# A change to a kernel

A Trainium2 kernel in raw Bass. Each change is traced through the code before it is run; then its result is given, and at the end why.

## The inputs

From the reference program:

~~~python
D_MODEL = 1024
BATCH = 1
SEQ = 256
DEPTH = 2
CTX_LEN = 256
GRID_W = 64
N_MIXERS = 2
EXPAND = 2
D_INNER = EXPAND * D_MODEL
MLSTM_HEADS = 4
MLSTM_HEAD_DIM = D_INNER // MLSTM_HEADS
CHUNK = 64
CONV_K = 3
FOURIER_GROUPS = 8
FOURIER_GROUP_DIM = D_INNER // FOURIER_GROUPS
N_MLSTM_LAYERS = (DEPTH + 1) // 2
N_FOURIER_LAYERS = DEPTH // 2
LAST_MLSTM = ((DEPTH - 1) // N_MIXERS) * N_MIXERS
EPS = 1e-6
H = MLSTM_HEADS
DH = MLSTM_HEAD_DIM
N_EVEN = (DEPTH + 1) // 2
N_ODD = DEPTH // 2
D_A = D_MODEL // 2
A_CONV = 3
D_B = D_MODEL // 2
POOL_WINDOWS = (2, 4, 8, 16)
POOL_GROUPS = len(POOL_WINDOWS)
POOL_GC = D_B // POOL_GROUPS
EV_IN = 3 * D_A + D_B
EV_MIX = D_A + D_B
D_C = D_MODEL // 2
HEAD_DIM = 64
H_C = D_C // HEAD_DIM
Q_BLOCK = 128
D_D = D_MODEL // 2
D_CONV = 31
OD_IN = 3 * D_C + H_C + 2 * D_D
OD_MIX = D_C + D_D
D_FF = int(math.ceil((8 * D_MODEL / 3) / 256) * 256)
ALPHA = (2.0 * DEPTH) ** 0.25
BETA = (8.0 * DEPTH) ** -0.25
LN_EPS = 1e-5
def setup_inputs(seed=0):
    out = dict(first_inputs(seed))
    for name, value in second_inputs(seed + 1).items():
        if name != "x":
            out[name + "_2"] = value
    return out
def setup_inputs(seed=0):
    import zlib
    import numpy as np
    out = dict(_drawn_inputs(seed))
    spreads = {}
    factors = {'m_conv_b': 2.893,
     'm_b_i': 21.848,
     'od_forget_b_2': 39.488,
     'od_dw_b_2': 8.0,
     'od_cn_g_2': 6.015,
     'od_cn_b_2': 21.749}
    for name, (base, spread) in spreads.items():
        noise = np.random.default_rng([zlib.crc32(name.encode()), seed]).standard_normal(out[name].shape)
        drawn = base * np.exp(spread * noise) if base else spread * noise
        out[name] = __import__('jax').numpy.asarray(drawn.astype(out[name].dtype))
    for name, factor in factors.items():
        out[name] = (out[name] * factor).astype(out[name].dtype)
    return out
~~~

## The kernel

This version passes the check below. Parts that the changes do not touch are left out, as marked.

~~~python
from contextlib import ExitStack
import numpy as np
import concourse.bass as bass
from concourse import mybir
F32 = mybir.dt.float32
F32R = mybir.dt.float32r
ALU = mybir.AluOpType
ACT = mybir.ActivationFunctionType
AX = mybir.AxisListType
P = 128
D = 1024
KD = D // P
SEQ = 256
CTX = 256
TOK = CTX + SEQ
E = 2048
KE = E // P
HEADS = 4
DH = E // HEADS
HC = DH // P
# ... lines 21 to 40 left out
UNROLL = 4
# ... lines 42 to 44 left out
N_ADA0, N_XM, N_QK, N_OZ, N_ADA1, N_MOUT = 8, 8, 8, 16, 16, 8
# ... lines 46 to 50 left out
for _name, _n in (("xm", N_XM), ("qk", N_QK), ("oz", N_OZ), ("mout", N_MOUT),
# ... lines 52 to 58 left out
ODIN_BLOCKS = (0, 1, 2, 3, 4, 6, 5, 7, 8, 9)
def block_of(q):
    if STARTS["oz"] <= q < STARTS["mout"]:
        t = q - STARTS["oz"]
        q = STARTS["oz"] + 2 * (t // 4) + t % 2 + N_OZ // 2 * (t % 4 // 2)
# ... lines 64 to 97 left out
def since(kind, name):
    total = 0
    for other, (n, centred, split, keep) in NORMS.items():
# ... lines 101 to 103 left out
        total += {"mean": centred, "centred": centred * n, "var": 1, "root": 1, "hi": split * n,
# ... lines 105 to 109 left out
    def step(self, ins):
        ins.then_inc(self.sem, 1)
        self.n += 1
# ... lines 113 to 120 left out
def program(nc, w_in, x_in, ctx_in, vec_in, vec2_in, cst_in, dft_in, fsel_in, row_in, out):
    with ExitStack() as ctx:
        sems = {}
        def S(name):
            if name not in sems:
                sems[name] = ctx.enter_context(nc.semaphore(name))
            return sems[name]
        def tensors(stack):
            return lambda name, shape, dtype=F32: stack.enter_context(nc.sbuf_tensor(name, list(shape), dtype))
# ... lines 130 to 141 left out
        ones_h = sb("ones_h", (P, P))
        ones = sb("ones", (P, P))
        modl = sb("modl", (P, 6 * KD, 2))
        scl = sb("scl", (P, 3 * KD))
        eps = sb("eps", (P, 2))
        rstd = sb("rstd", (P, TOK))
        warm = sb("warm", (P, 1))
        def one_place(name, shape, *others):
            out = []
            for n, (nm, sh, dt) in enumerate((*others, (name, shape, F32))):
                stack = first if n == len(others) else ExitStack()
                out.append(tensors(stack)(nm, sh, dt))
                if stack is not first:
                    stack.close()
            return out
        first = ExitStack()
        sa = tensors(first)
        both_stack = ExitStack()
        h = tensors(both_stack)("h", (P, 2, 2, KD, SEQ), F32R)
        both_stack.close()
        hc, hl = h[:, 0], h[:, 1]
        head_hi, room = one_place("room", (P, KE, CTX), ("head_hi", (P, KE * CTX), F32R))
        sa("hl_room", (P, KE, SEQ))
        xsplit, y_hi, o_sb = one_place("o_sb", (P, KE, SEQ), ("xsplit", (P, 2, HC, TOK), F32R),
                                       ("y_hi", (P, KE, SEQ), F32R))
        ada_room, head_lo, wexp2 = one_place("wexp", (P, 2, 2, 4, SEQ), ("ada_room", (P, KE, SEQ), F32),
                                             ("head_lo", (P, KE * SEQ), F32R))
        y_rest, V = one_place("V", (P, HC + KE, TOK), ("y_rest", (P, HC + KE, TOK), F32R))
# ... lines 170 to 176 stand in the diff
        def head_parts(a, tail):
            x2 = a[:, 0:HC * TOK].rearrange("p (k j) -> p k j", j=TOK)
            q = a[:, HC * TOK:HC * (TOK + QG)].rearrange("p (k j) -> p k j", j=QG)
            r = a[:, HC * (TOK + QG):HC * (TOK + QG) + (HC - 1) * SEQ].rearrange("p (k j) -> p k j", j=SEQ)
            return x2, q, [r[:, k, :] for k in range(HC - 1)] + [tail]
        (x2_hi, q_hi, r_hi), (x2_lo, q_lo, r_lo) = head_parts(head_hi, tail_hi), head_parts(head_lo, tail_lo[:, :])
        def conv_parts(hd):
            return (x2_hi, x2_lo) if hd % 2 else (xsplit[:, 0], xsplit[:, 1])
        gcol = sa("gcol", (P, 2, 4, HEADS))
        fold = sa("fold", (P, 32))
        gate_fold = sa("gate_fold", (P, 16))
        wexp = [wexp2[:, b] for b in range(2)]
        def ada_home(n):
            if n < 4:
                flat = (o_sb, ada_room)[n // 2][:, 8 * (n % 2):8 * (n % 2) + 8, :]
            elif n < 7:
                flat = V[:, 4 * (n - 2):4 * (n - 2) + 4, :]
            else:
                flat = xconv[:, KD:KD + 4, :]
            return flat.rearrange("p a b -> p (a b)")
        gates = V[:, KE + 2, :]
        em = [V[:, KE + 2 + n, :].rearrange("p (d j) -> p d j", d=2) for n in range(2)]
        z_sb = [V[:, KE + n, :].rearrange("p (b j) -> p b j", b=2) for n in range(2)]
        def y_lo(c):
            return y_rest[:, HC * (c // HC) + c % HC // 2, (c % 2) * SEQ:(c % 2 + 1) * SEQ]
        scores = xconv[:, :, 0:CTX].rearrange("p (h t) j -> p h t j", h=HEADS)
        def work(n):
            return room[:, 4 * n:4 * n + 4, :]
# ... lines 205 to 246 left out
        ps = ctx.enter_context(nc.psum_tensor("ps", [P, 8, 512], F32))
# ... lines 248 to 277 left out
        def _(sp):
# ... lines 279 to 282 left out
            def load_ada(a):
# ... lines 284 to 288 left out
                at = a if a < N_ADA0 else a + STARTS["mout"]
                sp.dma_start(ada_home(n), w_in[at]).then_inc(ada_loaded[n], 16)
# ... lines 291 to 329 left out
        def _(pe):
            mm = nc.tensor.matmul
# ... lines 332 to 336 left out
            def walk(n, q0, body):
                for t in range(min(n, UNROLL)):
                    slot(q0, body, t, t)
                at = UNROLL
                if n // UNROLL > 2:
# ... lines 342 to 344 left out
                    at = n // UNROLL * UNROLL
                for t in range(at, n):
                    slot(q0, body, t, t)
            def triple(dst, w, x, start, stop):
                (w_h, w_l), (x_h, x_l) = w, x
                mm(dst, w_h, x_h, start=start, stop=False, skip_group_check=True)
                mm(dst, w_h, x_l, start=False, stop=False, skip_group_check=True)
                return mm(dst, w_l, x_h, start=False, stop=stop, skip_group_check=True)
# ... lines 353 to 365 left out
            def column_sum(dst, weight, src, n, ready, done, before=0):
                for k in range(n):
                    if ready is not None:
                        pe.wait_ge(ready, before + k + 1)
                    last = mm(dst, weight, src(k), start=(k == 0), stop=(k == n - 1))
                last.then_inc(done, 1)
            pe.wait_ge(S("silc_ready"), 1)
            def ada_rows(a):
# ... lines 374 to 377 left out
                at, count = (a - N_ADA0, N_ADA1) if late else (a, N_ADA0)
                for j in range(2):
                    for g in range(4):
                        last = mm(ps[32 * g:32 * g + 32, 5 + late, 0:SEQ],
                                  silc[:, 4 * j + g, 30 - 2 * at:62 - 2 * at], w[:, 4 * j + g, :],
                                  start=(at == 0 and j == 0), stop=(at == count - 1 and j == 1),
                                  skip_group_check=True)
                last.then_inc(S("ada_done"), 1)
            def ada_turn(late):
# ... lines 387 to 390 left out
                for b in range(2):
                    col = (4 * N_ADA0 if late else 0) + n * b
                    last = mm(ps[:, 4, col:col + n], arow[:, b * P:(b + 1) * P], fold[:, 0:n],
                              start=True, stop=True)
                last.then_inc(S("ada_turned"), 1)
            for a in range(N_ADA0):
                ada_rows(a)
                if a == 2:
                    pe.wait_ge(S("ones_ready"), 3)
                    column_sum(ps[:, 7, :], ones_d[:, :], lambda k: V[:, k, :], KD, S("squares_0"),
# ... lines 401 to 459 left out
            def query_gates(hd):
# ... lines 461 to 463 left out
                for e in range(HC):
                    last = mm(ps[32 * e:32 * e + 32, 2, :], vcol("gate_w", (HC * hd + e) * 16, 32),
                              V[:, HC * hd + e, :], start=True, stop=True, skip_group_check=True)
                last.then_inc(S("query_gates_done"), 1)
            def queries_to_tokens(hd):
                pe.wait_ge(S("lo_ready"), 2 * (STARTS["qk"] + 2 * hd + 1) + 2)
                pe.wait_ge(S("query_gates_moved"), hd + 1)
                for d in range(HC):
                    mm(ps[:, 3 + d, SEQ:QG], rstd[:, d * P:(d + 1) * P], fold[:, 0:16],
                       start=True, stop=False, skip_group_check=True)
# ... lines 474 to 494 left out
            def gates_of(hd):
                for d in range(HC):
                    mm(ps[32 * d:32 * d + 32, 7, :], conv_gates[:, d, :, :], xconv[:, HC * hd + d, :],
                       start=(hd == 0), stop=False, skip_group_check=True)
                for e in range(HC):
                    g = (e + 1) % HC
                    n = 32 if g else 16
                    last = mm(ps[32 * g:32 * g + n, 7, :], vcol("gate_w", (2 * KE + HC * hd + e) * 16, n),
                              V[:, HC + HC * hd + e, :], start=False, stop=(hd == HEADS - 1), skip_group_check=True)
# ... lines 504 to 523 left out
            for g in range(4):
                last = mm(ps[0:4, g, :], gate_fold[:, 4 * g:4 * g + 4], gates, start=True, stop=True)
# ... lines 526 to 536 left out
            def mout_half(t, half):
                c = 2 * t + half
                if t == 0 and half == 0:
                    pe.wait_ge(S("oz_moved"), N_OZ)
# ... lines 541 to 543 left out
                for m in range(KD):
                    last = triple(acc[:, m, :], [w[:, t % 2, half, m * P:(m + 1) * P] for w in deep_tiles],
                                  (y_hi[:, c, :], y_lo(c)), c == 0 and m % 2 == 0, half == 1)
                    if t == N_MOUT - 1 and half == 1 and m in (1, 3, 5):
                        last.then_inc(S("bank_summed"), 1)
                last.then_inc(S("slot_done") if half else S("half_used"), 1)
            def halves(a, z):
                for n in range(a, z):
                    if n < 2 * N_OZ:
                        oz_half(n // 2, n % 2)
                    else:
                        mout_half((n - 2 * N_OZ) // 2, n % 2)
            def columns():
                pe.wait_ge(S("g_ready"), 1)
                pe.wait_ge(S("scores_moved"), HEADS)
                for d in range(2):
                    for t in range(4):
                        last = nc.tensor.transpose(ps[:, 4, (d * 4 + t) * 4:(d * 4 + t) * 4 + 4],
                                                   grow(d)[:, 0, t // 2, (t % 2) * P:(t % 2 + 1) * P],
                                                   ident[0:HEADS, 0:HEADS])
                last.then_inc(S("gcol_done"), 1)
            def spread(hd):
                if hd:
                    pe.wait_ge(S("diag_ready"), hd)
                    pe.wait_ge(S("wexp_ready"), hd)
                else:
                    pe.wait_ge(S("floor_ready"), 1)
                sel = cc("select", hd * P, (hd + 1) * P)
                mm(ps[:, 0, :], sel, room[:, 4:6, :], start=True, stop=True)
                mm(ps[:, 1, :], sel, room[:, 6:8, :], start=True, stop=True).then_inc(S("spread_done"), 1)
            def denominators(hd):
# ... lines 575 to 582 stand in the diff
                    pe.wait_ge(S("gcol_ready"), 1)
                if hd:
                    pe.wait_ge(S("heads_moved"), hd)
                for e in range(HC):
                    for t in range(4):
                        last = mm(ps[:, (4 if hd < HEADS - 1 else 0) + e // 2, (e % 2) * SEQ:(e % 2 + 1) * SEQ],
                                  V[:, HC * hd + t, e * P:(e + 1) * P], scores[:, hd, t, :],
                                  start=(t == 0), stop=(t == 3))
                last.then_inc(S("values_done"), 1)
            def head_mean(hd):
                pe.wait_ge(S("heads_moved"), hd + 1)
                if hd:
                    pe.wait_ge(S("head_root"), hd)
                column_sum(ps[:, 3, 0:SEQ], ones_h[:, :], lambda k: work(2 * (hd % 2))[:, k, :], HC, None,
# ... lines 597 to 604 stand in the diff
            spread(0)
            halves(8, 11)
# ... lines 607 to 613 stand in the diff
                halves(at + 3, at + 4)
# ... lines 615 to 621 stand in the diff
                               S("norm_mean"), since("in", name))
                column_sum(var_ps, weight[:, :], lambda k: sqs[:, k, :], n, S("norm_squares"),
                           S("norm_var"), since("squares", name))
            def grouped_sum(src, ready, before, part):
                for j in range(2):
                    for g in range(4):
                        pe.wait_ge(ready, before + 4 * j + g + 1)
                        last = mm(ps[32 * g:32 * g + 32, 2, part * SEQ:(part + 1) * SEQ], ones_d[:, 0:32],
                                  src[:, 4 * j + g, :], start=(j == 0), stop=(j == 1), skip_group_check=True)
                last.then_inc(S("norm_part"), 1)
            def fold_groups(name, part, dst, done):
                pe.wait_ge(S("ones_ready"), 4)
                pe.wait_ge(S("norm_part_moved"), since("part", name) + NORMS[name][1] * part + 1)
                mm(dst, ones[:, :], gate[:, part, :], start=True, stop=True).then_inc(done, 1)
            def centring(name):
                grouped_sum(X, S("norm_in"), since("in", name), 0)
                fold_groups(name, 0, raw_mean, S("norm_mean"))
            def raw_project(n, name, norm, moved, before=0, last_slot=None, cols=SEQ + 2):
                def body(t, u, s, half):
                    fixed = isinstance(t, int)
                    bank = PAIRS[3 if fixed and t == N_FFI - 1 else u]
                    if half == 0:
                        if not fixed or t >= 4:
                            pe.wait_ge(moved, t + (before - 3 + 2 * (fixed and t == N_FFI - 1)))
                        if fixed and t == 1:
                            grouped_sum(sq, S("norm_squares"), since("squares", norm), 1)
                        if fixed and t == 3:
                            pe.wait_ge(S("norm_root"), since("root", norm) + 1)
# ... lines 650 to 692 left out
            def pool_map():
                pe.wait_ge(S("evin_moved"), N_EVIN - 2)
                for g in range(KH):
                    pe.wait_ge(S("pooled_ready"), g + 1)
                    last = mm(ps[:, 4 + g // 2, (g % 2) * SEQ:(g % 2 + 1) * SEQ], pool_w[:, g, :], h2[:, g, :],
# ... lines 698 to 708 left out
            def forget():
                pe.wait_ge(S("norm_out"), since("out", "ffn0") + KD)
                for k in range(KD):
                    last = mm(ps[0:FH, 4, 0:SEQ], forget_w[:, k, :], X[:, k, :], start=(k == 0),
# ... lines 713 to 732 left out
            def logits(hd):
# ... lines 734 to 736 left out
                for t in range(2):
                    n, at = P * (t + 1), t * SEQ
                    mm(ps[:, bank, at:at + n], U[:, hd, t * P:(t + 1) * P], U[:, FH + hd, 0:n],
                       start=True, stop=False, skip_group_check=True)
                    last = mm(ps[:, bank, at + n - P:at + n], ident, cc("mask_b"), start=False, stop=True,
                              skip_group_check=True)
# ... lines 743 to 752 left out
            def attend(hd):
# ... lines 754 to 759 left out
                at = SEQ * b
                mm(ps[:, c % 2, at:at + SEQ], vtok[:, 0, c * P:(c + 1) * P], probT[:, b, 0, :],
                   start=True, stop=False, skip_group_check=True)
                mm(ps[:, c % 2, at + P:at + SEQ], vtok[:, 1, c * P:(c + 1) * P], probT[:, b, 1, P:SEQ],
                   start=False, stop=True, skip_group_check=True).then_inc(S("attn_done"), 1)
# ... lines 765 to 782 left out
            def mixed_slot(t):
                def body(t, u, s, half):
                    c = (KH + 2 * t + half) % (2 * KH)
                    if t == 0 and half == 1:
# ... lines 787 to 790 left out
                        column_sum(conv_mean, ones_h[:, :], lambda k: acc31[:, k, :], KH, S("norm_in"),
# ... lines 792 to 808 left out
            column_sum(conv_var, ones_h[:, :], lambda k: sq[:, k, :], KH, S("norm_squares"),
# ... lines 810 to 815 left out
        def _(act):
            do = nc.scalar.activation
            chain = Chain(act, S("act_order"))
            def hi(q, i=0, per=0, halves=(0, 1)):
# ... lines 820 to 822 left out
                for half in halves:
# ... lines 824 to 826 left out
                    do(w_hi[:, q % 2, part], ring[:, q % RING, part], ACT.Copy).then_inc(S("hi_ready"), 1)
            def load_root():
                chain.join()
                chain.step(do(warm[:, :], eps[:, 0:1], ACT.Sqrt))
            def units(n, name, body=None):
# ... lines 832 to 841 left out
                at = UNROLL
                if n // UNROLL > 2:
# ... lines 844 to 846 left out
                    at = (n // UNROLL - 1) * UNROLL
                for t in range(at, n):
# ... lines 849 to 855 left out
            do(silc[:, :, 30:32], vcol("c", 0, 2 * KD).rearrange("p (k t) -> p k t", t=2), ACT.Silu)\
                .then_inc(S("silc_ready"), 1)
            def move_rows(late):
# ... lines 859 to 861 left out
                do(arow[:, :], ps[:, 5 + late, 0:SEQ], ACT.Copy).then_inc(S("ada_moved"), 1)
# ... lines 863 to 869 left out
            do(rstd[:, :], ps[:, 7, :], ACT.Sqrt, bias=eps[:, 0:1]).then_inc(S("root_0"), 1)
# ... lines 871 to 873 left out
            for k in range(KD):
                if k == 4:
                    hi(STARTS["xm"] + 1)
                for t, col, dst in ((0, 1, hc), (1, 0, hl)):
                    act.wait_ge(S("rooted_0"), 2 * t + k // 4 + 1)
                    do(dst[:, 0, k, :], V[:, k, t * CTX:t * CTX + SEQ], ACT.Identity,
                       bias=modl[:, k, col:col + 1], scale=scl[:, t * KD + k:t * KD + k + 1])\
# ... lines 881 to 883 left out
            def move_xm(i, u):
                act.wait_ge(S("slot_done"), i * 2 + (STARTS["xm"] + u + 1))
                for b in range(2):
                    do(V[:, i * 4 + (HC + 2 * u + b), :], ps[:, 2 * u + b, :], ACT.Copy)\
# ... lines 888 to 898 left out
            def round_head(hd):
# ... lines 900 to 903 left out
                for k in range(HC):
                    act.wait_ge(S("xconv_ready"), HC * hd + k + 1)
                    do(conv_parts(hd)[0][:, k, :], xconv[:, HC * hd + k, :], ACT.Copy).then_inc(S("xc_rounded"), 1)
# ... lines 907 to 919 left out
            for hd in range(HEADS):
# ... lines 921 to 925 left out
                for e in range(HC):
                    act.wait_ge(S("queries_turned"), 4 * hd + e + 1)
                    do(V[:, HC * hd + e, :], ps[:, TQ_BANKS[e], :], ACT.Copy).then_inc(S("queries_turned_moved"), 1)
                for e in range(HC):
                    act.wait_ge(S("keys_turned"), 4 * hd + e + 1)
                    ins = do(head_tiles[0][:, 1, e, :], ps[:, TK_BANKS[e], :], ACT.Copy)
                    if e % 2:
                        ins.then_inc(S("hi_ready"), 1)
                do(q_hi[:, :, SEQ:], key_gate_weights(hd), ACT.Copy, scale=DH ** -0.5)\
                    .then_inc(S("key_gates_rounded"), 1)
                act.wait_ge(S("query_gates_done"), hd + 1)
                do(rstd[:, :], ps[:, 2, :], ACT.Copy).then_inc(S("query_gates_moved"), 1)
                for b in range(2):
# ... lines 939 to 942 left out
                    do(q_hi[:, 2 * b:2 * b + 2, 0:SEQ], ps[:, b, :].rearrange("p (e j) -> p e j", e=2), ACT.Copy,
                       scale=DH ** -0.5).then_inc(S("qk_rounded"), 1)
# ... lines 945 to 949 left out
                for d in range(HC):
# ... lines 951 to 954 left out
                    do(r_hi[d], ps[:, 3 + d, 0:SEQ], ACT.Copy).then_inc(S("qk_rounded"), 1)
                if hd == HEADS - 1:
                    hi(STARTS["qk"] + 2 * hd + 3)
                for t in range(4):
                    act.wait_ge(S("v_turned"), 4 * hd + t + 1)
                    do(V[:, HC * hd + t, :], ps[:, t, :], ACT.Copy).then_inc(S("v_moved"), 1)
            def softplus_of_minus(x, t, ready, done):
# ... lines 962 to 964 left out
                chain.step(do(t, t, ACT.Exp, scale=-1.0))
                chain.join()
                do(t, t, ACT.Ln, bias=1.0).then_inc(done, 1)
# ... lines 968 to 977 left out
            def next_slot(t):
                hi(STARTS["oz"] + t + 2)
                if t < N_OZ:
                    move_oz(t)
            def weigh(hd):
                w = wexp[hd % 2]
                act.wait_ge(S("spread_done"), hd + 1)
                if hd >= 2:
                    act.wait_ge(S("probs_ready"), hd - 1)
                else:
                    act.wait_ge(S("gcol_ready"), 1)
                    act.wait_ge(S("wexp_clear"), 4)
                chain.step(do(em[hd % 2], ps[:, 1, :].rearrange("p (d j) -> p d j", d=2), ACT.Copy))
                act.wait_ge(S("diag_ready"), hd + 1)
                for d, t, lo, hi in ((0, 0, 0, SEQ), (0, 1, 0, SEQ), (0, 2, P, SEQ),
                                     (1, 0, 0, SEQ), (1, 1, 0, SEQ), (1, 3, 0, P)):
                    chain.step(do(w[:, d, t, lo:hi], ps[:, 0, d * SEQ + lo:d * SEQ + hi], ACT.Exp,
                                  bias=gcol[:, d, t, hd:hd + 1]))
                for n, (d, t, lo) in enumerate(((0, 2, 0), (0, 3, P), (1, 2, 0), (1, 3, P))):
                    last = do(w[:, d, t, lo:lo + P], w[:, d, t, lo:lo + P], ACT.Exp)
                    if n < 3:
                        chain.step(last)
                last.then_inc(S("wexp_ready"), 1)
            def move_values(hd):
                act.wait_ge(S("values_done"), hd + 1)
                if hd >= 2:
                    act.wait_ge(S("y_ready"), hd - 1)
                at = 4 if hd < HEADS - 1 else 0
                do(work(2 * (hd % 2)), ps[:, at:at + 2, :].rearrange("p b (c j) -> p (b c) j", c=2), ACT.Copy)\
                    .then_inc(S("heads_moved"), 1)
            def squares(hd):
                act.wait_ge(S("head_centred"), hd + 1)
# ... lines 1010 to 1020 stand in the diff
                do(y_hi[:, HC * hd:HC * hd + HC, :], work(2 * (hd % 2)), ACT.Copy).then_inc(S("y_rounded"), 1)
            for t in range(3):
                next_slot(t)
            act.wait_ge(S("m_ready"), 1)
            do(grow(3)[:, 0], grow(3)[:, 0], ACT.Exp, scale=-1.0).then_inc(S("floor_ready"), 1)
            next_slot(3)
# ... lines 1027 to 1033 stand in the diff
                move_values(n)
                if n:
# ... lines 1036 to 1043 stand in the diff
                   ACT.Copy).then_inc(S("shift_hi"), 1)
            for t in range(N_OZ + 2, N_OZ + N_MOUT - 1):
                next_slot(t)
            act.wait_ge(S("y_ready"), HEADS)
            round_shift(modl[:, 3 * KD:4 * KD, 0])
            load_root()
            hi(STARTS["fin"] + 1, halves=(0,))
            def norm(name, bias, n=KD, src=X, centred=True, split=True, keep=True):
                for k in range(n):
                    kind = "centred" if centred else "in"
                    act.wait_ge(S(f"norm_{kind}"), since(kind, name) + k + 1)
                    do(sq[:, k, :], src[:, k, :], ACT.Square).then_inc(S("norm_squares"), 1)
                act.wait_ge(S("norm_var"), since("var", name) + 1)
                e = 1 if centred else 0
                do(rstd[:, 0:SEQ], var_ps, ACT.Sqrt, bias=eps[:, e:e + 1]).then_inc(S("norm_root"), 1)
                def shift(dst, k, done):
                    act.wait_ge(S("norm_scaled"), since("scaled", name) + k + 1)
                    if bias is None:
                        do(dst[:, k, :], sq[:, k, :], ACT.Copy).then_inc(done, 1)
                    else:
                        do(dst[:, k, :], sq[:, k, :], ACT.Identity, bias=bias(k)).then_inc(done, 1)
                if split:
                    for k in range(n):
                        shift(x_hi, k, S("norm_hi"))
                if keep:
                    for k in range(n):
                        shift(X, k, S("norm_out"))
            def split_raw(name, stage, gain):
                centred = NORMS[name][1]
                if centred:
                    hi(STARTS[stage] + 1, halves=(1,))
                    act.wait_ge(S("norm_part"), since("part", name) + 1)
                    do(gate[:, 0, :], ps[:, 2, 0:SEQ], ACT.Copy).then_inc(S("norm_part_moved"), 1)
                kind = "centred" if centred else "in"
                for k in range(KD):
                    act.wait_ge(S(f"norm_{kind}"), since(kind, name) + k + 1)
                    do(x_hi[:, k, :], X[:, k, :], ACT.Copy, scale=gain(k)).then_inc(S("norm_hi"), 1)
                    do(sq[:, k, :], X[:, k, :], ACT.Square).then_inc(S("norm_squares"), 1)
                if not centred:
                    hi(STARTS[stage] + 1, halves=(1,))
                act.wait_ge(S("norm_part"), since("part", name) + centred + 1)
                do(gate[:, 1, :], ps[:, 2, SEQ:2 * SEQ], ACT.Copy).then_inc(S("norm_part_moved"), 1)
            def raw_root(name):
                act.wait_ge(S("norm_var"), since("var", name) + 1)
                e = 1 if NORMS[name][1] else 0
                do(rstd[:, 0:SEQ], raw_var, ACT.Sqrt, bias=eps[:, e:e + 1]).then_inc(S("norm_root"), 1)
            split_raw("rms1", "fin", lambda k: scl[:, 2 * KD + k:2 * KD + k + 1])
            def move_fin(t, u):
# ... lines 1092 to 1098 left out
                for b in range(2):
                    if t < 8:
                        last = do(g_hi[:, 2 * t + b, :], product[t % 2][:, b, :], ACT.Identity,
                                  bias=shift_of[:, u, b:b + 1])
                    else:
                        last = do(zf[:, 2 * (t - 8) + b, :], product[t % 2][:, b, :], ACT.Silu,
                                  bias=shift_of[:, u, b:b + 1])
# ... lines 1106 to 1108 left out
            for t in range(N_FIN):
                hi(STARTS["fin"] + t + 2)
                move_fin(t, t % 4)
                if t == 9:
                    act.wait_ge(S("dft_ready"), 16)
                    do(dft_parts[0], dft[:, :, :], ACT.Copy).then_inc(S("dft_rounded"), 1)
            for g in range(GROUPS):
                if g >= 2:
                    act.wait_ge(S("f_done"), g - 1)
                for n in range(2):
                    act.wait_ge(S("pq_done"), 2 * g + n + 1)
                    do(pq[0][:, g % 2, n, :], ps[:, 2 * (g % 2) + n, 0:DFT_C], ACT.Copy).then_inc(S("pq_rounded"), 1)
# ... lines 1121 to 1128 left out
            def feed_forward(l):
                name = f"mix{l}"
                split_raw(name, f"ffi{l}", lambda k: vcol(f"mix_g{l}", k))
                def gating(t, u):
# ... lines 1133 to 1138 left out
                    do(gate[:, u % 2, :], product[u % 2][:, 0, :], ACT.Silu, bias=shift_of[:, u, 0:1])\
                        .then_inc(S("gate_ready"), 1)
                    if fixed and 16 <= t < 20:
                        for k in range(2 * t - 32, 2 * t - 30):
                            act.wait_ge(S("norm_scaled"), since("scaled", name) + k + 1)
                            do(X[:, k, :], X[:, k, :], ACT.Identity, bias=vcol(f"mix_b{l}", k))\
# ... lines 1145 to 1150 left out
            def move_odin(t):
# ... lines 1152 to 1161 left out
                if t < 8:
                    at = 4 * ODIN_BLOCKS[t] - 16
                    chain.step(do(U[0:FD, at:at + 4:2, :], src[0:FD], ACT.Copy))
                    last = do(U[FD:P, at + 1:at + 4:2, :], src[FD:P], ACT.Copy)
                else:
                    last = do(vtok[:, :, (t - 8) * SEQ:(t - 7) * SEQ], src, ACT.Copy)
                last.then_inc(S("odin_moved"), 1)
            def exponentials(hd):
                act.wait_ge(S("max_ready"), hd + 1)
                for t in range(2):
                    n = P * (t + 1)
                    last = do(logit[:, hd, t, 0:n], ps[:, 4 + hd % 4, t * SEQ:t * SEQ + n], ACT.Exp, scale=FD ** -0.5,
                              bias=stat[:, 1, 2 * hd + t:2 * hd + t + 1],
# ... lines 1175 to 1178 left out
            def weighed(hd):
                act.wait_ge(S("sum_ready"), hd + 1)
                for t in range(2):
                    a = logit[:, hd, t, 0:P * (t + 1)]
                    last = do(a, a, ACT.Copy, scale=stat[:, 2, 2 * hd + t:2 * hd + t + 1])
# ... lines 1184 to 1186 left out
            def move_turned(hd):
# ... lines 1188 to 1190 left out
                chain.step(do(probT[:, hd % 2, 0, :], ps[:, 2 + hd % 2, 0:SEQ], ACT.Copy))
                do(probT[:, hd % 2, 1, P:SEQ], ps[:, 2 + hd % 2, 3 * P:4 * P], ACT.Copy)\
                    .then_inc(S("probT_moved"), 1)
            def round_attention(c):
                act.wait_ge(S("attn_done"), 2 * c + 2)
                chain.step(do(g_hi[0:FD, KH + c, :], ps[0:FD, c % 2, 0:SEQ], ACT.Copy))
                do(g_hi[FD:P, KH + c, :], ps[FD:P, c % 2, SEQ:2 * SEQ], ACT.Copy).then_inc(S("attn_rounded"), 1)
# ... lines 1198 to 1246 left out
            do(rstd[:, 0:SEQ], conv_var, ACT.Sqrt, bias=eps[:, 1:2]).then_inc(S("norm_root"), 1)
            for k in range(KH):
                act.wait_ge(S("norm_scaled"), since("scaled", "conv") + k + 1)
                do(sq[:, k, :], acc31[:, k, :], ACT.Silu, bias=vcol("cn_b", k)).then_inc(S("conv_whole"), 1)
# ... lines 1251 to 1253 left out
            hi(STARTS["odout"] + 5, halves=(0,))
            feed_forward(1)
        @block.gpsimd
        def _(pool):
# ... lines 1258 to 1322 left out
        def _(dve):
            v = nc.vector
            chain = Chain(dve, S("dve_order"))
            def lo(q, i=0, per=0, halves=(0, 1)):
                if isinstance(q, int) and q >= SLOTS:
                    return
                for half in halves:
# ... lines 1330 to 1333 left out
            def units(n, name, body=None):
                q0 = STARTS[name]
                for t in range(min(n, UNROLL)):
                    lo(q0 + t + 2, halves=() if body is None and t == n - 1 else (0, 1))
                    if body is not None:
                        body(t, t)
                at = UNROLL
                if n // UNROLL > 2:
# ... lines 1342 to 1346 left out
                    at = (n // UNROLL - 1) * UNROLL
                for t in range(at, n):
                    lo(q0 + t + 2, halves=() if body is None and t == n - 1 else (0, 1))
                    if body is not None:
                        body(t, t % 4)
            v.memset(silc[:, :, :], 0.0).then_inc(S("silc_clear"), 1)
            chain.step(v.memset(eps[:, 0:1], RMS_EPS))
            chain.step(v.memset(eps[:, 1:2], LN_EPS))
            v.memset(ones_d[:, :], 1.0 / D).then_inc(S("ones_ready"), 1)
            v.memset(ones_h[:, :], 1.0 / HALF).then_inc(S("ones_ready"), 1)
            v.memset(ones[:, :], 1.0).then_inc(S("ones_ready"), 1)
# ... lines 1358 to 1366 left out
            chain.step(v.reciprocal(rstd[:, :], rstd[:, :]))
# ... lines 1368 to 1370 left out
            for t, src in enumerate((ctx_room, X)):
                for h in range(2):
                    k = slice(KD // 2 * h, KD // 2 * (h + 1))
                    v.tensor_tensor(V[:, k, t * CTX:t * CTX + SEQ], src[:, k, :],
                                    wide(rstd[:, t * CTX:t * CTX + SEQ], KD // 2), ALU.mult)\
# ... lines 1376 to 1517 left out
            v.tensor_tensor(rows2(0), rows2(0), rows2(6), ALU.subtract).then_inc(S("g_ready"), 1)
            dve.wait_ge(S("g_ready"), 1)
            scan(4, 0, 0.0, ALU.max, ALU.max)
            lo(STARTS["oz"] + 3)
            lat = lambda a: grow(a, 2)[:, :, 1, :]
            chain.step(v.tensor_tensor(grow(3)[:, 0], lat(4), lat(6), ALU.add))
            chain.step(v.tensor_scalar(grow(2)[:, 0], lat(4), -1.0, None, ALU.mult))
            chain.join()
            v.tensor_scalar(grow(3)[:, 0], grow(3)[:, 0], -88.0, None, ALU.max).then_inc(S("m_ready"), 1)
            lo(STARTS["oz"] + 4)
            dve.wait_ge(S("gcol_done"), 1)
            v.tensor_copy(gcol[:, :, :, :].rearrange("p d t h -> p (d t h)"), ps[:, 4, 0:32])\
                .then_inc(S("gcol_ready"), 1)
            dve.wait_ge(S("gcol_ready"), 1)
            def mask_diagonals(hd):
                dve.wait_ge(S("spread_done"), hd + 1)
                if hd >= 2:
                    dve.wait_ge(S("den_done"), hd - 1)
                for n, (d, t, lo) in enumerate(((0, 2, 0), (0, 3, P), (1, 2, 0), (1, 3, P))):
                    ins = v.scalar_tensor_tensor(wexp[hd % 2][:, d, t, lo:lo + P], ps[:, 0, d * SEQ + lo:d * SEQ + lo + P],
                                                 gcol[:, d, t, hd:hd + 1], cc("mask_b" if d else "mask_f"),
                                                 ALU.add, ALU.add)
                    if n < 3:
                        chain.step(ins)
                ins.then_inc(S("diag_ready"), 1)
            def normalise(hd):
                w = wexp[hd % 2]
                dve.wait_ge(S("den_done"), hd + 1)
# ... lines 1546 to 1554 stand in the diff
                for d in range(2):
                    chain.step(v.tensor_tensor(w[:, d], w[:, d], wide(r[:, d, :], 4), ALU.mult))
                chain.join()
                v.tensor_tensor(scores[:, hd], w[:, 0], w[:, 1], ALU.add).then_inc(S("probs_ready"), 1)
            def centre(hd):
                dve.wait_ge(S("head_mean"), hd + 1)
                a = work(2 * (hd % 2))
                v.tensor_tensor(a, a, wide(ps[:, 3, 0:SEQ], HC), ALU.subtract).then_inc(S("head_centred"), 1)
            def weigh_scores(hd):
                dve.wait_ge(S("wexp_ready"), hd + 1)
                w = wexp[hd % 2]
                chain.step(v.tensor_tensor(w[:, 0], w[:, 0], scores[:, hd], ALU.mult))
                v.tensor_tensor(w[:, 1], w[:, 1], scores[:, hd], ALU.mult).then_inc(S("weighted_ready"), 1)
                dve.wait_ge(S("weighted_ready"), hd + 1)
            def apply_z(n):
                dve.wait_ge(S("oz_moved"), 4 * (n // 2) + n % 2 + 3)
                for a, name in ((o_sb, "ln_w"), (xconv, "skip")):
                    for b in range(2):
                        c = 2 * n + b
                        t = a[:, c, :] if name == "ln_w" else a[:, c, CTX:TOK]
                        v.scalar_tensor_tensor(t, t, vcol(name, c), z_sb[n % 2][:, b, :], ALU.mult, ALU.mult)\
                            .then_inc(S("z_applied"), 1)
            def finish_head(hd):
                a = work(2 * (hd % 2))
                c = slice(HC * hd, HC * hd + HC)
                dve.wait_ge(S("z_applied"), 8 * (hd + 1))
                dve.wait_ge(S("head_root"), hd + 1)
                chain.step(v.reciprocal(rstd[:, 0:SEQ], rstd[:, 0:SEQ]))
                chain.join()
                chain.step(v.tensor_tensor(a, a, wide(rstd[:, 0:SEQ], HC), ALU.mult))
                chain.join()
                chain.step(v.tensor_tensor(a, a, o_sb[:, c, :], ALU.mult))
                chain.join()
                v.tensor_tensor(a, a, xconv[:, c, CTX:TOK], ALU.add).then_inc(S("head_scaled"), 1)
            def rest_of_y(hd):
                dve.wait_ge(S("y_rounded"), hd + 1)
                c = slice(HC * hd, HC * hd + HC)
                dst = y_rest[:, HC * hd:HC * hd + 2, :].rearrange("p r (b j) -> p (r b) j", b=2)
                v.tensor_tensor(dst, work(2 * (hd % 2)), y_hi[:, c, :], ALU.subtract).then_inc(S("y_ready"), 1)
            mask_diagonals(0)
            lo(STARTS["oz"] + 5)
            apply_z(0)
            apply_z(1)
            weigh_scores(0)
            lo(STARTS["oz"] + 6)
            for n in range(HEADS):
                normalise(n)
                lo(STARTS["oz"] + 7 + 3 * n)
                if n + 1 < HEADS:
                    mask_diagonals(n + 1)
                lo(STARTS["oz"] + 8 + 3 * n)
                if n:
                    finish_head(n - 1)
                if n + 1 < HEADS:
                    weigh_scores(n + 1)
                centre(n)
                if n:
                    rest_of_y(n - 1)
                for z in ((2,), (3,), (4, 5), (6, 7))[n]:
                    apply_z(z)
                lo(STARTS["oz"] + 9 + 3 * n)
            lo(STARTS["mout"] + 3)
            dve.wait_ge(S("den_done"), HEADS)
            v.memset(ones[:, :], 1.0 / 32).then_inc(S("ones_ready"), 1)
            finish_head(HEADS - 1)
            rest_of_y(HEADS - 1)
            for t in range(4, N_MOUT + 1):
                lo(STARTS["mout"] + t)
            def norm(name, gain, centred, n=KD, src=X, bias=None, split=True, late=None):
                dst = sq if src is X else src
                if centred:
                    dve.wait_ge(S("norm_mean"), since("mean", name) + 1)
                    for k in range(n):
                        v.tensor_tensor(src[:, k, :], src[:, k, :], mean_ps, ALU.subtract)\
                            .then_inc(S("norm_centred"), 1)
                if late is not None:
                    lo(late, halves=(1,))
                if centred:
                    dve.wait_ge(S("norm_centred"), since("centred", name) + n)
                dve.wait_ge(S("norm_root"), since("root", name) + 1)
                chain.step(v.reciprocal(rstd[:, 0:SEQ], rstd[:, 0:SEQ]))
                chain.join()
                for k in range(n + split):
                    if k < n:
                        v.scalar_tensor_tensor(dst[:, k, :], src[:, k, :], gain(k), rstd[:, 0:SEQ],
                                               ALU.mult, ALU.mult).then_inc(S("norm_scaled"), 1)
                    if split and k >= 1:
                        k -= 1
                        dve.wait_ge(S("norm_hi"), since("hi", name) + k + 1)
                        v.scalar_tensor_tensor(x_lo[:, k, :], sq[:, k, :], 0.0 if bias is None else bias(k),
                                               x_hi[:, k, :], ALU.add, ALU.subtract)\
                            .then_inc(S("norm_split"), 1)
            def residual(name, stage, index, term):
                for m in range(KD):
                    if m % 2 == 0:
# ... lines 1650 to 1654 left out
                lo(STARTS[after[stage]] + 1, halves=(0,))
                dve.wait_ge(S("norm_in"), since("in", name) + KD)
            def rest_of_shift(n, bias):
                dve.wait_ge(S("shift_hi"), n + 1)
                v.tensor_tensor(x_both[1][:, :, SEQ:], bias.rearrange("p (k o) -> p k o", o=1)
                                .to_broadcast([P, KD, 2]), x_both[0][:, :, SEQ:], ALU.subtract)
            def raw_norm(name, stage, index, term, gain):
# ... lines 1662 to 1675 left out
                if centred:
                    lo(STARTS[after[stage]] + 1, halves=(0,))
# ... lines 1678 to 1685 left out
                lo(STARTS[after[stage]] + 1, halves=(1,) if centred else (0, 1))
            def raw_inverse(name):
                dve.wait_ge(S("norm_root"), since("root", name) + 1)
                chain.step(v.reciprocal(rstd[:, 0:SEQ], rstd[:, 0:SEQ]))
                chain.join()
            def raw_product(dst, bank):
                return v.tensor_tensor(dst, ps[:, bank:bank + 2, 0:SEQ], wide(rstd[:, 0:SEQ], 2), ALU.mult)
# ... lines 1693 to 1793 left out
            for t in range(N_EVIN):
# ... lines 1795 to 1800 left out
                if t == 1:
                    for k in range(KD):
                        v.scalar_tensor_tensor(X[:, k, :], X[:, k, :], vcol("norm_f", k), rstd[:, 0:SEQ],
# ... lines 1804 to 1832 left out
            def feed_forward(l):
                name = f"mix{l}"
                def gating(t, u):
# ... lines 1836 to 1849 left out
                    if fixed and 1 <= t < 4:
                        for k in range(KD)[3 * t - 3:3 * t]:
                            v.scalar_tensor_tensor(X[:, k, :], X[:, k, :], vcol(f"mix_g{l}", k), rstd[:, 0:SEQ],
# ... lines 1853 to 1856 left out
                norm(f"ffn{l}", lambda k: vcol(f"ffn_g{l}", k), True, bias=lambda k: vcol(f"ffn_b{l}", k),
# ... lines 1858 to 1983 left out
            dve.wait_ge(S("norm_root"), since("root", "conv") + 1)
            chain.step(v.reciprocal(rstd[:, 0:SEQ], rstd[:, 0:SEQ]))
            chain.join()
            dve.wait_ge(S("norm_centred"), since("centred", "conv") + KH)
            for k in range(KH):
                v.scalar_tensor_tensor(acc31[:, k, :], acc31[:, k, :], vcol("cn_g", k), rstd[:, 0:SEQ],
# ... lines 1990 to 2092 left out
~~~

## The check

Each version is built for the chip and then run in the instruction-level simulator with its race detector on. The run must end, and the outputs must be finite and agree with the reference within bounds. A version can fail by a data race, a semaphore race, a deadlock, NaN or inf, wrong values, a read of memory that it has not written, or a refusal by the build. The simulator fills memory that was never written with NaN and refuses most reads of bytes that still belong to an earlier tile. The race detector takes semaphore waits and drains, with what follows from them, as order. Queue order serves between TensorE's matmuls and transposes, except in the row-tile case below; on another engine it does not order a compute instruction's write after an earlier compute instruction's read, whatever the distance. It also counts as data races, when nothing orders them, two engines on one PSUM bank and 32-partition quadrant, reads included; two matmuls from different row tiles of one tiling mode into one bank and quadrant; and two Pool instructions in which different Q7 cores both read or both write the same 16 partitions, the cores being counted from each operand's start partition. A wait on an engine's compute instruction covers its earlier compute instructions. Most reads of SBUF or PSUM bytes last written under another tensor's name are refused, padding included.

## Change 1, to the kernel above

~~~diff
--- before.py
+++ after.py
@@ -170,7 +170,7 @@
         xconv = sa("xconv", (P, KE, TOK))
         arow, tail_lo, ones_row = one_place("ones_row", (HEADS, CTX), ("arow", (P, SEQ), F32),
                                             ("tail_lo", (P, SEQ), F32R))
-        silc, gate_and_tail, _ = one_place("gate_room", (P, 2, SEQ), ("silc", (P, KD, 62), F32),
+        silc, gate_and_tail, den_parts = one_place("den_parts", (P, 2, SEQ), ("silc", (P, KD, 62), F32),
                                            ("gate_and_tail", (P, 2, SEQ), F32R))
         tail_hi = gate_and_tail[:, 1, :]
         conv_gates = sa("conv_gates", (P, HC, 2, 16))
@@ -575,8 +575,12 @@
                 pe.wait_ge(S("weighted_ready"), hd + 1)
                 w = wexp[hd % 2]
                 for t in range(4):
-                    last = mm(ps[:, 2, :], ones[:, :], w[:, :, t, :], start=(t == 0), stop=(t == 3))
-                last.then_inc(S("den_done"), 1)
+                    last = mm(ps[32 * t:32 * t + 32, 2, :], ones[:, 0:32], w[:, :, t, :], start=True, stop=True,
+                              skip_group_check=True)
+                last.then_inc(S("den_parts_done"), 1)
+            def fold_denominators(hd):
+                pe.wait_ge(S("den_parts_moved"), hd + 1)
+                mm(ps[:, 2, :], ones[:, :], den_parts[:, :, :], start=True, stop=True).then_inc(S("den_done"), 1)
             def mix_values(hd):
                 pe.wait_ge(S("probs_ready"), hd + 1)
                 if hd == 0:
@@ -597,8 +601,13 @@
                            S("head_mean"))
             def head_var(hd):
                 pe.wait_ge(S("head_squares"), hd + 1)
-                column_sum(ps[:, 3, SEQ:2 * SEQ], ones_h[:, :], lambda k: work(3)[:, k, :], HC, None,
-                           S("head_var"))
+                for c in range(HC):
+                    last = mm(ps[32 * c:32 * c + 32, 3, SEQ:2 * SEQ], ones_h[:, 0:32], work(3)[:, c, :],
+                              start=True, stop=True, skip_group_check=True)
+                last.then_inc(S("var_parts_done"), 1)
+            def fold_var(hd):
+                pe.wait_ge(S("var_parts_moved"), hd + 1)
+                mm(ps[:, 3, SEQ:2 * SEQ], ones[:, :], arow[:, :], start=True, stop=True).then_inc(S("head_var"), 1)
             halves(0, 7)
             columns()
             halves(7, 8)
@@ -607,7 +616,11 @@
             for n in range(HEADS):
                 at = 11 + 6 * n
                 denominators(n)
-                halves(at, at + 3)
+                halves(at, at + 1)
+                fold_denominators(n)
+                if n:
+                    fold_var(n - 1)
+                halves(at + 1, at + 3)
                 if n + 1 < HEADS:
                     spread(n + 1)
                 mix_values(n)
@@ -615,7 +628,10 @@
                 head_mean(n)
                 halves(at + 4, at + 6)
                 head_var(n)
-            halves(11 + 6 * HEADS, 2 * (N_OZ + N_MOUT))
+            at = 11 + 6 * HEADS
+            halves(at, at + 1)
+            fold_var(HEADS - 1)
+            halves(at + 1, 2 * (N_OZ + N_MOUT))
             def norm(name, centred, n=KD, weight=ones_d, src=X, sqs=sq):
                 if centred:
                     column_sum(mean_ps, weight[:, :], lambda k: src[:, k, :], n, S("norm_in"),
@@ -1010,11 +1026,17 @@
                 if hd:
                     act.wait_ge(S("head_var"), hd)
                 do(work(3), work(2 * (hd % 2)), ACT.Square).then_inc(S("head_squares"), 1)
+            def move_den(hd):
+                act.wait_ge(S("den_parts_done"), hd + 1)
+                do(den_parts[:, :, :], ps[:, 2, :], ACT.Copy).then_inc(S("den_parts_moved"), 1)
+            def move_var(hd):
+                act.wait_ge(S("var_parts_done"), hd + 1)
+                do(arow[:, :], ps[:, 3, SEQ:2 * SEQ], ACT.Copy).then_inc(S("var_parts_moved"), 1)
             def root(hd):
                 act.wait_ge(S("head_var"), hd + 1)
                 if hd:
                     act.wait_ge(S("y_rounded"), hd)
-                do(rstd[:, 0:SEQ], ps[:, 3, SEQ:2 * SEQ], ACT.Sqrt, bias=eps[:, 0:1])\
+                do(rstd[:, 0:SEQ], ps[:, 3, SEQ:2 * SEQ], ACT.Sqrt, bias=eps[:, 0:1], scale=1.0 / 32)\
                     .then_inc(S("head_root"), 1)
             def round_y(hd):
                 act.wait_ge(S("head_scaled"), hd + 1)
@@ -1027,7 +1049,10 @@
             weigh(0)
             next_slot(4)
             for n in range(HEADS):
+                move_den(n)
                 next_slot(5 + 3 * n)
+                if n:
+                    root(n - 1)
                 next_slot(6 + 3 * n)
                 if n + 1 < HEADS:
                     weigh(n + 1)
@@ -1036,8 +1061,9 @@
                     round_y(n - 1)
                 squares(n)
                 next_slot(7 + 3 * n)
-                root(n)
+                move_var(n)
             next_slot(N_OZ + 1)
+            root(HEADS - 1)
             round_y(HEADS - 1)
             def round_shift(bias):
                 do(x_both[0][:, :, SEQ:], bias.rearrange("p (k o) -> p k o", o=1).to_broadcast([P, KD, 2]),
@@ -1546,9 +1572,9 @@
                 r = em[hd % 2]
                 chain.join()
                 den = ps[:, 2, :].rearrange("p (d j) -> p d j", d=2)
-                chain.step(v.scalar_tensor_tensor(r, den, -1.0, r, ALU.mult, ALU.max))
+                chain.step(v.scalar_tensor_tensor(r, den, -1.0 / 32, r, ALU.mult, ALU.max))
                 chain.join()
-                chain.step(v.tensor_tensor(r, den, r, ALU.max))
+                chain.step(v.scalar_tensor_tensor(r, den, 1.0 / 32, r, ALU.mult, ALU.max))
                 chain.join()
                 chain.step(v.reciprocal(r, r))
                 chain.join()
~~~

### Trace

1. Hunks in order.
 - Allocation: `den_parts` (P,2,SEQ) F32 replaces the discarded `gate_room`, on the bytes of `silc` and `gate_and_tail`.
 - PE `denominators`: four matmuls with 32 output columns go into the four quadrants of bank 2 and increment `den_parts_done`. New `fold_denominators` waits `den_parts_moved`, multiplies by `ones` and increments `den_done`.
 - PE `head_var`: four matmuls go into the quadrants of bank 3, columns 256 to 511 (`var_parts_done`). New `fold_var` multiplies `arow` by `ones[:, :]` and increments `head_var`.
 - PE loop: the folds come after half `at`, and `fold_var(HEADS - 1)` comes after half 35.
 - ACT: `move_den` and `move_var` are added, and `root` gets scale 1/32.
 - ACT loop: `root(n-1)` moves into the next turn, and `root(3)` follows `next_slot(N_OZ + 1)`.
 - DVE `normalise`: -1/32 and 1/32 factors.

2. Does `one_place` return the right handles? It lists the others first and the named tensor last, so the order is `silc, gate_and_tail, den_parts`. `den_parts` holds 512 fp32 per partition (2048 bytes), as did `gate_room`, so space does not grow. `move_den` writes all of it under its own name before the fold reads it. Earlier PE reads of `tail_hi` come before the matmul that increments `den_parts_done`, and a wait on that covers them. The bytes are safe.

3. `arow` shares bytes with `ones_row` and `tail_lo`. `move_var(0)` waits `var_parts_done` 1, which follows `head_squares`, `head_centred` and, on DVE, the scans before `m_ready`. The readers of `ones_row` are left out, but the printed scan precedes that point. ACT writes all 128 partitions by 256 as `arow`, and `fold_var` reads exactly that.

4. Denominator values. Tile t leaves its column sum in each of the 32 partitions of quadrant t. The all-ones fold over 128 partitions gives 32 times the total, which DVE scales by 1/32 in both the negative and the positive branch. `em` stays unscaled, as before. For the variance, `ones_h` holds 1/HALF, the fold again gives 32 times, and `scale=1.0 / 32` is applied before the eps bias. The arithmetic is right while `ones` holds 1.0.

5. Matmul legality. Each stationary operand is 128 rows by 32 columns and outputs start at partitions 0, 32, 64 and 96. The Trainium skill's PSUM page says groups in different quadrants of one bank are independent, so four `start=True` writes do not disturb each other. All have K=128, so no row tiles differ. Free sizes are 512 and 256, within one bank.

6. Bank 2 order. The parts are written, then ACT waits `den_parts_done` and reads, PE waits `den_parts_moved` and folds, and DVE waits `den_done` and reads. The next `denominators(n+1)` waits `weighted_ready` n+2, incremented by DVE after `normalise(n)` read the bank. That chain is closed.

7. Bank 3 order. `head_var(n)` waits `head_squares`, which follows `head_centred`, so DVE has finished reading the mean. `move_var` reads after `var_parts_done` and the fold follows `var_parts_moved`. `root` reads after `head_var`. The next `head_mean(n)` waits `S("head_root"), hd`, so ACT's read is finished. `work(3)` is rewritten by `squares(n)` only after `head_var` n. Nothing overlaps.

8. Could the moved root deadlock? Turn n=1 on PE: `denominators(1)`, half 17, `fold_denominators(1)`, `fold_var(0)`. ACT: `move_den(1)`, `next_slot(8)` needing halves 16 and 17 (both issued before the fold), then `root(0)` waiting `head_var` 1. DVE `finish_head(0)` waits `head_root` 1. Turn 3 has the same shape with half 29 and slot 14. At the end, `next_slot(17)` performs `hi(STARTS["oz"] + 19)`, which is mout+3; it needs at most slot mout+1 free, and that slot is finished by half 35. Then `root(3)`. No cycle shows.

9. Who else touches `ones`? DVE has, after its head loop, `dve.wait_ge(S("den_done"), HEADS)` followed by `v.memset(ones[:, :], 1.0 / 32).then_inc(S("ones_ready"), 1)`. Before the change, the last matmul reading `ones` in this phase was `denominators(3)`, which made `den_done` reach 4, so that wait guarded the overwrite. Now `fold_var` also reads `ones`.

10. Which folds come after `den_done` reaches 4? `fold_denominators(3)` brings it to 4. `fold_var(2)` follows at once, and `fold_var(3)` much later, after half 35. For `fold_var(2)`: DVE's turn n=3 calls `finish_head(2)`, which waits `head_root` 3. `root(2)` waited `head_var` 3, incremented by `fold_var(2)`. The memset is later on DVE, so this read is ordered.

11. For `fold_var(3)`: what DVE does before the memset is `centre(3)` (waits `head_mean` 4), `rest_of_y(2)`, `apply_z(6)`, `apply_z(7)`, `lo(STARTS["oz"] + 18)`, `lo(STARTS["mout"] + 3)`, then the `den_done` wait. The consumer of this fold, `finish_head(3)` with its wait `head_root` 4, stands after the memset. So `head_var` 4 orders nothing before the overwrite.

12. Can `lo(STARTS["mout"] + 3)` supply the order? Its wait lines are left out. Weights use two buffers (`w[:, t % 2, half, ...]`), so it may wait for mout+1 to be released. The last matmul of that slot is in half 35 (`35 - 32 = 3`, t=1, half 1), incrementing `slot_done`. `fold_var(3)` is issued after it: `halves(at, at + 1)` with at=35, then `fold_var(HEADS - 1)`. A wait on half 35 covers earlier PE work, not the fold behind it. The rounding it depends on, `hi` of mout+3, runs in `next_slot(N_OZ + 1)`, before `root(HEADS - 1)`. The ACT side therefore does not carry `head_var` 4 either.

13. PE's read of all of `ones` in `fold_var(3)` and DVE's write of all of `ones` are thus unordered. Were the memset first, the folded variance would be 32 times too small. In likely timing the fold starts soon after half 35, while DVE still waits for the high part and computes two low halves, so the numbers may come out right. The race detector goes by ordering and would report the pair anyway.

14. Remaining place: reuse of `arow` and `den_parts` by the next head. `move_var(n)` waits the later `var_parts_done`, whose matmuls are behind `fold_var(n-1)` on PE; `move_den` is the same behind the earlier fold. These are ordered.

15. Weighing: the new folds, banks and aliases hold. The one fault is `ones`, overwritten under a guard (`den_done` 4) that no longer names its last reader. It does not depend on the schedule, since no printed wait links the two accesses. The forecast is a data race on `ones` between `fold_var(3)` and the memset, with wrong values only a possible companion.

Verdict before the run: it fails with a data race (chance of passing: 5 in 100).

### Result

The version failed with a data race.

~~~text
RaceCondition: Single-core race (core 0)
WRITE(ones) without proper synchronization with prior op READ(ones) which is PE instruction #2424, but this WRITE is only synchronized with PE instructions through #2423.
Prior Instruction I-2979 :  PE Matmult wait:S[var_parts_moved]>=4 out=[dt.float32@ps_set+1792:[[4096, 128], [1, 256]]] in=[dt.float32@arow_set:[[256, 128], [1, 256]], dt.float32@ones_set:[[128, 128], [1, 128]]] start_tensor_calc=True stop_tensor_calc=True tile_size=(128, 128) tile_position=(0, 0)  update:S[head_var]++1
Current Instruction I-11922 : DVE Memset wait:S[den_done]>=4 out=[dt.float32@ones_set:[[128, 128], [1, 128]]] mode=Const constant=1023410176  update:S[ones_ready]++1
~~~

## Trying a fix

Step 13 found this fault: PE #2424 (I-2979, `var_parts_moved` 4, `head_var`) is `fold_var(3)` reading `ones`; DVE I-11922 is the 1/32 memset behind `den_done` 4, ordered through #2423 only. Waiting for `head_var` 4 supplies the missing order and covers the earlier folds.

~~~diff
--- before.py
+++ after.py
@@ -1641,5 +1641,5 @@
                 lo(STARTS["oz"] + 9 + 3 * n)
             lo(STARTS["mout"] + 3)
-            dve.wait_ge(S("den_done"), HEADS)
+            dve.wait_ge(S("head_var"), HEADS)
             v.memset(ones[:, :], 1.0 / 32).then_inc(S("ones_ready"), 1)
             finish_head(HEADS - 1)
~~~

`fold_var(3)` makes the fourth `head_var` increment and is the last read of `ones` before the memset. PE reaches it without needing that memset, and `finish_head(3)` already needs the same fold through `head_root` 4, so no cycle arises. Space is unchanged. The remaining risk is a left-out later user of the bytes of `arow` or `den_parts`, whose guard may predate the change. A pass is much likelier. Chance of passing: 88 in 100.

The patched version passed the check.

The run confirms that waiting for `head_var` 4 removes the race on `ones`, and no further fault showed; the patched version was not run on a chip. The patch cures the fault and keeps both folds. It gives up only an early memset: `finish_head(HEADS - 1)`, next on DVE, already needed that fold. A wait for `head_root` 4 at the same line would also order it. The wait in `lo`, which the forecast left open, is in lines left out.

## Why change 1 failed

The deciding rule comes from the check: a wait on an engine's compute instruction covers that instruction and its earlier compute instructions, not a later one. Before the change, `denominators(3)` both raised `den_done` to 4 and was the last printed reader of `ones` in this phase, so one wait protected the overwrite.

The overview skill page calls unsynchronised access to one memory a real hazard. On a chip an early memset would make the variance 32 times too small; likely timing would hide it (not run).

The trace in hindsight. Steps 9 to 12 decided it and hold: the stale guard, `fold_var(2)` covered through `head_root` 3, and `fold_var(3)` left uncovered.

Step 12 inferred the waits in `lo` from lines left out, as step 8 did for the slot waits, and step 3 left the readers of `ones_row` open. The patched version, which keeps these folds and aliases, ran to its end without a report, so no deadlock or `arow` race appeared there. The wrong values of step 13 were not run.

To carry over. When a change adds a later reader of a tile that is afterwards overwritten, check that some wait, at the overwrite or earlier on its path, orders the overwrite after that reader. The increment that used to mark the end of the reads may no longer do so.
